# A change to a kernel

A Trainium2 kernel in Tile. Each change is traced through the code before it is run; then its result is given, and at the end why.

## The inputs

From the reference program:

~~~python
D_MODEL = 1024
BATCH = 1
SEQ = 256
DEPTH = 2
HEAD_DIM = 64
GDN_WIDTH = 3 * D_MODEL // 8
CONV_WIDTH = D_MODEL // 4
FOX_WIDTH = D_MODEL - GDN_WIDTH - CONV_WIDTH
MIX_WIDTH = GDN_WIDTH + CONV_WIDTH + FOX_WIDTH
GDN_HEADS = GDN_WIDTH // HEAD_DIM
FOX_HEADS = FOX_WIDTH // HEAD_DIM
GDN_SHORT_CONV = 4
GDN_CHUNK = 64
CONV_KERNEL = 31
FOX_BLOCK = 128
FFN_DENSE = ((8 * D_MODEL // 3 + 127) // 128) * 128
N_EXPERTS = 8
TOP_K = 2
FFN_EXPERT = 7 * D_MODEL // 2
MOE_BLOCK = 128
N_DENSE = (DEPTH + 1) // 2
N_MOE = DEPTH // 2
DEEPNORM_ALPHA = (2 * DEPTH) ** 0.25
DEEPNORM_BETA = (8 * DEPTH) ** -0.25
LN_EPS = 1e-5
NORM_EPS = 1e-6
IN_SIZES = (GDN_WIDTH, GDN_WIDTH, GDN_WIDTH, GDN_HEADS, GDN_HEADS, GDN_WIDTH,
            2 * CONV_WIDTH,
            FOX_WIDTH, FOX_WIDTH, FOX_WIDTH, FOX_HEADS)
IN_COLS = sum(IN_SIZES)
DEPTH_2 = 1
CHUNK = 64
Q_BLOCK = 128
A_HEADS = 8
A_HEAD_DIM = 64
A_WIDTH = A_HEADS * A_HEAD_DIM
IDX_HEADS = 4
IDX_DIM = 64
TOPK_MAX = 256
def setup_inputs(seed=0):
    out = dict(first_inputs(seed))
    for name, value in second_inputs(seed + 1).items():
        if name != "x":
            out[name + "_2"] = value
    return out
def setup_inputs(seed=0):
    import zlib
    import numpy as np
    out = dict(_drawn_inputs(seed))
    spreads = {}
    factors = {'gdn_norm_w': 3.026,
     'cnv_dw_b': 3.656,
     'cnv_ln_g': 3.473,
     'cnv_ln_b': 7.7,
     'ffn1_norm_2': 4.639,
     'mix_norm_2': 3.427,
     'a_q_gain_2': 8.0,
     'a_k_gain_2': 8.0,
     'ssm_lambda_re_2': 64.0,
     'ssm_lambda_im_2': 27.8,
     'ssm_log_dt_2': 30.232,
     'ssm_b_re_2': 39.816,
     'ssm_b_im_2': 40.448,
     'ssm_c_re_2': 40.36,
     'ssm_c_im_2': 39.4,
     'mem_norm_2': 8.0,
     'm_q_gain_2': 8.0,
     'm_k_gain_2': 8.0,
     'ffn2_norm_2': 7.118,
     'final_norm_2': 7.762,
     'rel_bias_2': 4.414}
    for name, (base, spread) in spreads.items():
        noise = np.random.default_rng([zlib.crc32(name.encode()), seed]).standard_normal(out[name].shape)
        drawn = base * np.exp(spread * noise) if base else spread * noise
        out[name] = jnp.asarray(drawn.astype(out[name].dtype))
    for name, factor in factors.items():
        out[name] = (out[name] * factor).astype(out[name].dtype)
    return out
~~~

## The kernel

This version passes the check below. Parts that the changes do not touch are left out, as marked.

~~~python
import math
from contextlib import ExitStack, contextmanager
import numpy as np
import concourse.bass as bass
import concourse.tile as tile
from concourse import mybir
F32 = mybir.dt.float32
F32R = mybir.dt.float32r
BF16 = mybir.dt.bfloat16
I32 = mybir.dt.int32
U32 = mybir.dt.uint32
AF = mybir.ActivationFunctionType
ALU = mybir.AluOpType
AX = mybir.AxisListType
LOGEXP, SILU, SIGMOID = "natural_log_exp_and_others", "silu_and_others", "sigmoid_and_others"
P = 128
D = 1024
KC = D // P
T = 256
# ... lines 20 to 30 left out
    same = (r // 64) == (c // 64)
# ... lines 32 to 70 left out
PCOLS2 = [("f1n", 8), ("mxn", 8), ("f2n", 8), ("men", 8), ("aqg", 1), ("akg", 1), ("mqg", 1), ("mkg", 1),
          ("sd", 2), ("lre", 8), ("lim", 8), ("ldt", 8), ("bre", 128), ("bim", 128), ("cre", 128), ("cim", 128)]
def offsets(cols):
    o, d = 0, {}
    for n, w in cols:
# ... lines 76 to 80 left out
class Net:
    def __init__(self, ctx, tc, A, dbg=None):
        self.tc, self.nc, self.A, self.ctx = tc, tc.nc, A, ctx
        self.dbg = dbg or {}
        nc = self.nc
        E = ctx.enter_context
        self.cp = E(tc.tile_pool(name="consts", bufs=1))
        self.raw = E(tc.tile_pool(name="raw", bufs=4))
        self.wp = E(tc.tile_pool(name="wp", bufs=3))
        self.ap = E(tc.tile_pool(name="act", bufs=1))
        self.dp = E(tc.tile_pool(name="dram", bufs=1, space=bass.MemoryType.DRAM))
# ... lines 92 to 103 left out
        self.bias_t, self.places = {}, [(self.raw, "raw")] * 4
        self.table(LOGEXP)
# ... lines 106 to 116 left out
    def bias(self, v):
        if v not in self.bias_t:
            t = self.cp.tile([P, 1], F32, name=f"bias{len(self.bias_t)}")
            self.nc.vector.memset(t, v)
            self.bias_t[v] = t
        return self.bias_t[v]
    def col1(self, n):
        o, w = OFF1[n]
        return self.p1[:, o:o + w]
    def col2(self, n):
        o, w = OFF2[n]
        return self.p2[:, o:o + w]
# ... lines 129 to 149 stand in the diff
        mm(out, lh, rl, start=False, stop=False, skip_group_check=True)
        mm(out, ll, rh, start=False, stop=stop, skip_group_check=True)
    @contextmanager
    def banks(self, **tags):
        with self.tc.tile_pool(name="ps", bufs=1, space=bass.MemoryType.PSUM) as pool:
            self.pp, self.tags = pool, tags
            yield
    def ps(self, tag, name):
        return self.pp.tile([P, 512], F32, name=f"{tag}_{name}", tag=tag, bufs=self.tags[tag])
    @staticmethod
    def weave(*gens):
        gens = [iter(g) for g in gens]
        while gens:
            for g in list(gens):
                try:
                    next(g)
                except StopIteration:
                    gens.remove(g)
# ... lines 168 to 176 stand in the diff
            wl = wl.rearrange("p (k c) -> p k c", k=8)
# ... lines 178 to 188 stand in the diff
            for t in range(2):
                for k in range(n):
                    s = slice(t * P, t * P + P)
                    self.mm3(ps[:, t, :cols], xh[:, k0 + k, s], xl[:, k0 + k, s], wh[:, k, :], wl[:, k, :],
                             k0 + k == 0 and t == 0, k0 + k == nk - 1)
            k0 += n
        return ps
    def proj_s(self, tag, src, xT, cols, sb):
        xh, xl = xT
        (wh, wl), = self.weights(src, 8 * cols)
        wh, wl = (w.rearrange("p (k c) -> p k c", c=cols) for w in (wh, wl))
        ps = self.ps("a", "pS")
        for k in range(8):
            self.mm3(ps[:cols, :T], wh[:, k, :], wl[:, k, :], xh[:, k, :], xl[:, k, :], k == 0, k == 7)
        self.nc.scalar.activation(sb, ps[:cols, :T], AF.Copy)
        ps = self.ps(tag, "pSt").rearrange("p (t n) -> p t n", t=2)
        for t in range(2):
            self.nc.tensor.transpose(ps[:, t, :cols], sb[:, t * P:t * P + P], self.ident[:cols, :cols])
        return ps[:, :, :cols]
    def split_t(self, tag, x, hl, kcs, gains=None, src0=0):
# ... lines 209 to 212 left out
        for b in range(0, len(kcs), step):
# ... lines 214 to 219 left out
            if gains is None:
                k0, n = sub[0], len(sub)
                src = ps[:, :n].rearrange("p k t n -> p k (t n)")
                nc.scalar.activation(hi[:, k0:k0 + n, :], src, AF.Copy)
                nc.vector.tensor_tensor(lo[:, k0:k0 + n, :], src, hi[:, k0:k0 + n, :].bitcast(F32), op=ALU.subtract)
            else:
                for i, kc in enumerate(sub):
                    src = ps[:, i].rearrange("p t n -> p (t n)")
                    g = gains[:, kc:kc + 1]
                    nc.scalar.activation(hi[:, kc, :], src, AF.Copy, scale=g)
                    nc.vector.scalar_tensor_tensor(lo[:, kc, :], src, g, hi[:, kc, :].bitcast(F32),
                                                   op0=ALU.mult, op1=ALU.subtract)
    def new_xT(self):
        return (self.ap.tile([P, 8, T], F32R, name="xTh"), self.ap.tile([P, 8, T], F32R, name="xTl"))
    def load_rows(self, t, name, r0, n):
        src = self.A[name]
        self.nc.gpsimd.dma_start(t[:, :n, :], bass.AP(tensor=src.tensor, offset=src.offset + r0 * D,
# ... lines 237 to 242 left out
    def sigmoid(self, t, src):
        S = self.nc.scalar
        S.activation(t, src, AF.Exp, scale=-1.0)
        S.activation(t, t, AF.Ln, bias=self.bias(1.0))
        return S.activation(t, t, AF.Exp, scale=-1.0)
    def table(self, name, after=None):
        if after is None:
            self.nc.scalar.preload_act_table_set(name)
        else:
            with self.tc.issue_after(after.ins):
                self.nc.scalar.preload_act_table_set(name)
    def ffn(self, fp, s1, s3, s2, xT, evac, spare=iter(())):
        nc = self.nc
        nj = F1 // 256
        acc = [self.ps("acc", f"acc{i}") for i in range(4)]
        def up(j):
            p1 = self.proj_a(s1(j), xT)
            p3 = self.proj_a(s3(j), xT)
            s = fp.tile([P, 2, T], F32, name="ffs", bufs=2)
            self.last = nc.scalar.activation(s, p1, AF.Silu)
# ... lines 263 to 265 left out
            nc.scalar.activation(hh, s, AF.Copy)
            nc.vector.tensor_tensor(hl, s, hh.bitcast(F32), op=ALU.subtract)
            return hh, hl
        def down(j, hh, hl):
            for k, (wh, wl) in enumerate(self.weights(s2(j))):
                for t in range(2):
                    for h in range(2):
                        ts, hs = slice(t * P, t * P + P), slice(h * 512, h * 512 + 512)
                        self.mm3(acc[2 * t + h], hh[:, k, ts], hl[:, k, ts], wh[:, hs], wl[:, hs],
# ... lines 275 to 285 left out
        self.table(LOGEXP, self.last)
        down(nj - 1, *prev)
        for t in range(2):
            for h in range(2):
                evac(t, h, acc[2 * t + h])
    def mixer1(self, l, x, xT):
        nc, A, ident = self.nc, self.A, self.ident
        V, S, PE = nc.vector, nc.scalar, nc.tensor
        wA, wB, wS = A["w_in_a"], A["w_in_b"], A["w_in_s"]
        mp = self.mp
        half = (slice(0, 64), slice(64, 128))
        def mm(out, lhsT, rhs, start=True, stop=True, **kw):
            PE.matmul(out, lhsT, rhs, start=bool(start), stop=bool(stop), skip_group_check=True, **kw)
# ... lines 299 to 303 left out
        ps = self.proj_s("g", wS[l], xT, 18, mp.tile([18, T], F32, name="projs", tag="rowf"))
# ... lines 305 to 308 left out
        S.activation(ay, ay, AF.Exp, scale=-1.0)
# ... lines 310 to 322 left out
        ps = self.ps("g", "cum").rearrange("p (t n) -> p t n", t=2)
# ... lines 324 to 335 left out
        ps = self.ps("g", "rows")
        for t in range(2):
            PE.transpose(ps[:18, t * P:t * P + P], cum[:, t, 0:18], ident)
        S.activation(rowf, ps[:18, :T], AF.Copy)
        S.activation(rows[:, 0, :], ps[:18, :T], AF.Copy)
        V.tensor_tensor(rows[:, 1, :], rowf, rows[:, 0, :].bitcast(F32), op=ALU.subtract)
# ... lines 342 to 346 left out
        V.tensor_tensor(kdc, gl, gc, op=ALU.subtract)
# ... lines 348 to 350 left out
        def conv4(out, ps, ct):
            w = cw[:, ct * 4:ct * 4 + 4]
            S.activation(out, ps, AF.Copy, scale=w[:, 3:4])
# ... lines 354 to 357 left out
        def pair_in(p):
            psj = self.proj_a(wA[l, p], xT)
# ... lines 360 to 365 left out
        E = {}
# ... lines 367 to 382 left out
        def pair_front(p):
            kq = kqs[p]
            sg = mp.tile([P, 2, T], F32, name="sg", bufs=3)
            S.activation(sg, kq, AF.Square)
# ... lines 387 to 412 left out
            for i in range(2):
# ... lines 414 to 418 left out
                S.activation(lb[:, 4 * p + 2 * i:4 * p + 2 * i + 2].rearrange("p i r c -> p (i r c)"), pl, AF.Copy)
# ... lines 420 to 431 left out
        def invert32(p):
# ... lines 433 to 454 left out
            for q in (0, 64):
# ... lines 456 to 458 left out
                S.activation(x5[hi], px[hi], AF.Copy)
            yield
            pu = self.ps("g", "u64")[:, :P].rearrange("p (i n) -> p i n", i=4)
            for q in (0, 64):
# ... lines 463 to 465 left out
                S.activation(tu[lo, :, 32:64], pu[lo], AF.Copy)
            yield
        def token_k(p):
# ... lines 469 to 472 left out
            pv = ps[:, :T].rearrange("p (t h d) -> p t h d", t=2, h=2)
            for dst, co in ((kbg[p], bege), (kd[p], kdc)):
                V.tensor_tensor(dst.rearrange("p t (h d) -> p t h d", h=2), pv,
# ... lines 476 to 495 left out
        def solve(p):
# ... lines 497 to 507 left out
            S.activation(ut[:, :, p * P:p * P + P], pu[:, :T].rearrange("p (t n) -> p t n", t=2), AF.Copy)
            for c in range(2):
                S.activation(wT[:, p, :].rearrange("p (t n) -> p t n", t=2)[:, :, half[c]],
                             pw[c][:, :P].rearrange("p (t n) -> p t n", t=2), AF.Copy)
# ... lines 512 to 517 left out
        def spare(c):
            names = TILES_A[2 * c:2 * c + 2]
            ps = self.proj_a(wA[l, c][:, :1024 * len(names)], xT, tiles=len(names))
            for i, n in enumerate(names):
                if n[0] == "v":
                    value(ps[:, i, :], int(n[1]))
                else:
                    S.activation({"b": glu[:, 0:2], "a": glu[:, 2:4], "f": foxqk[:, 0:3], "g": foxqk[:, 3:6]}[n[0]][:, int(n[1]), :],
                                 ps[:, i, :], AF.Copy)
# ... lines 527 to 537 left out
        def fox():
# ... lines 539 to 541 left out
            ps = self.proj_b(wB[l, 0], xT)
            S.activation(fv[:, :, 0:256], ps, AF.Copy)
            yield
            ps = self.proj_b(wB[l, 1], xT)
            S.activation(fv[:, :, 256:384], ps[:, :, 0:128], AF.Copy)
            S.activation(gate[:, :, 0:128], ps[:, :, 128:256], AF.Copy)
            yield
            for t in range(2):
# ... lines 550 to 552 left out
                pr = mp.tile([P, 6, T], F32, name="fp")
                for hs in ((0, 2), (1, 3), (4,), (5,)):
# ... lines 555 to 565 left out
                    V.tensor_tensor(sx[:, 3, hv], cc[:, t, hv], sx[:, 3, hv], op=ALU.subtract)
# ... lines 567 to 572 left out
                for h0 in (0, 2, 4):
# ... lines 574 to 578 left out
                    S.activation(pT[h0][:, :, :t + 1, :], pt[:, :, :t + 1, :], AF.Copy)
# ... lines 580 to 597 left out
        def scan():
# ... lines 599 to 603 left out
            for j in range(4):
# ... lines 605 to 607 left out
                if j:
                    pv = self.ps("g", "ws")
                    for p in range(3):
                        mm(pv[r, p * P:p * P + P], wT[:, p, cs], st[:, p, :])
                    V.tensor_tensor(ut[r, t, :], ut[r, t, :], pv[r, :384], op=ALU.subtract)
# ... lines 613 to 633 left out
                S.activation(o_sb[r, t, :], po[r, :384], AF.Copy)
                yield
        cv, csq = mp.tile([P, 2, T], F32, name="ccv"), glu[:, 0:2, :]
        def conv():
# ... lines 638 to 659 left out
            S.activation(csq, cv, AF.Square)
# ... lines 661 to 673 left out
        def gates():
            gsg = late[3]
            ps = self.proj_b(wB[l, 2], xT)
            S.activation(gate[:, :, 128:384], ps, AF.Copy)
# ... lines 678 to 684 left out
        mT = self.new_xT()
        for c in range(2):
            g = msc[:, 3 + c:4 + c]
            S.activation(mT[0][:, 3 + c, :], cv[:, c, :], AF.Copy, scale=g)
            V.scalar_tensor_tensor(mT[1][:, 3 + c, :], cv[:, c, :], g, mT[0][:, 3 + c, :].bitcast(F32),
                                   op0=ALU.mult, op1=ALU.subtract)
        self.split_t("f", mixed, mT, range(5, 8), gains=msc, src0=3)
        for t in range(2):
            sq = late[3][:, t, :]
            S.activation(sq, o_sb[:, t, :], AF.Square)
            rs = mp.tile([P, 6], F32, name="ors", bufs=2)
            V.tensor_reduce(rs, sq.rearrange("p (h d) -> p h d", h=6), axis=AX.X, op=ALU.add)
            self.rsqrt(rs, rs, 1.0 / 64, 1e-6)
            V.tensor_tensor(sq.rearrange("p (h d) -> p h d", h=6), gate[:, t, :].rearrange("p (h d) -> p h d", h=6),
                            rs[:, :, None].to_broadcast([P, 6, 64]), op=ALU.mult)
            V.tensor_tensor(mixed[:, t, 0:384], sq, o_sb[:, t, :], op=ALU.mult)
        self.dump(f"mixed{l}", mixed)
        self.dump(f"cv{l}", cv)
        self.split_t("g", mixed, mT, range(0, 3), gains=msc, src0=0)
        r, st = x, self.new_stats()
        for c in range(4):
            ps = self.proj_b(A["w_out"][l, c], mT)
# ... lines 707 to 713 left out
    def layer_norm_T(self, tag, r, st, rows, n=4, silu=False):
        nc = self.nc
        mv, rs = self.ap.tile([P, 2, 2], F32, name="bnmv"), self.ap.tile([P, 2], F32, name="bnrs")
        for t in range(2):
            nc.vector.bn_aggr(out=mv[:, t, :], in_=st[:, t, :n, :])
        last = self.rsqrt(rs, mv[:, :, 1], 1.0, 1e-5)
        if silu:
            self.table(SILU, last)
        xT = self.new_xT()
        for h in range(2):
            s = slice(h * 512, h * 512 + 512)
            for t in range(2):
                nc.vector.scalar_tensor_tensor(r[:, t, s], r[:, t, s], mv[:, t, 0:1], rows[:, 0, s], op0=ALU.subtract, op1=ALU.mult)
# ... lines 727 to 729 left out
    def layer_norm_x(self, r, st, rows):
        nc = self.nc
        mv, rs = self.ap.tile([P, 2, 2], F32, name="bnmv"), self.ap.tile([P, 2], F32, name="bnrs")
        self.table(LOGEXP, nc.scalar.activation(rs, st[:, :, 0, 0], AF.Copy))
        for t in range(2):
            nc.vector.bn_aggr(out=mv[:, t, :], in_=st[:, t, :2, :])
        self.rsqrt(rs, mv[:, :, 1], 1.0, 1e-5)
        for t in range(2):
            nc.vector.scalar_tensor_tensor(r[:, t, :], r[:, t, :], mv[:, t, 0:1], rows[:, 0, :], op0=ALU.subtract, op1=ALU.mult)
# ... lines 739 to 741 left out
        xT = self.new_xT()
# ... lines 743 to 745 left out
        A, nc = self.A, self.nc
# ... lines 747 to 753 left out
    def moe(self, fp, x, xT):
        nc, A, ident = self.nc, self.A, self.ident
        V, S, PE = nc.vector, nc.scalar, nc.tensor
        ps = self.proj_s("t", A["router"], xT, NE, fp.tile([NE, T], F32, name="projs"))
# ... lines 758 to 769 left out
        ps = self.ps("t", "pos").rearrange("p (t n) -> p t n", t=2)
# ... lines 771 to 778 left out
        for t in range(2):
            S.activation(xh[:, t, :], x[:, t, :], AF.Copy)
            V.tensor_tensor(xl[:, t, :], x[:, t, :], xh[:, t, :].bitcast(F32), op=ALU.subtract)
# ... lines 782 to 785 left out
        def gather(e, g):
            g += [fp.tile([P, 8, 2 * P], F32R, name=f"xe{c}{e // 2 % 2}") for c in "hl"]
            for k in range(8):
                pg = self.ps("t", "gat").rearrange("p (a n) -> p a n", a=2)
                for a, src in enumerate((xh, xl)):
                    for t in range(2):
                        PE.matmul(pg[:, a, :], src[:, t, k * P:k * P + P], oh[:, t, e:e + 2, :],
                                  start=t == 0, stop=t == 1, skip_group_check=True)
                S.activation(g[0][:, k, :], pg[:, 0, :], AF.Copy)
                self.last = V.tensor_copy(g[1][:, k, :], pg[:, 1, :])
                yield
        def up(e, b, xe):
            o = slice((e % 2) * P, (e % 2) * P + P)
            pp = []
            for nm in ("moe_w1", "moe_w3"):
                ps = self.ps("a", "up")
                k0 = 0
                for c in range(2):
                    for wh, wl in self.weights(A[nm][e, b, c]):
                        for k in range(2):
                            s = slice(k * 512, k * 512 + 512)
                            self.mm3(ps, xe[0][:, k0, o], xe[1][:, k0, o], wh[:, s], wl[:, s], k0 == 0, k0 == 7)
                            k0 += 1
                pp.append(ps)
            s = fp.tile([P, 512], F32, name="mos", bufs=2)
            self.last = S.activation(s, pp[0], AF.Silu)
            V.tensor_tensor(s, s, pp[1], op=ALU.mult)
            return s
        def down(e, b, s, py):
# ... lines 815 to 819 left out
            S.activation(hh, ptv, AF.Copy)
            V.tensor_tensor(hl, ptv, hh.bitcast(F32), op=ALU.subtract)
            k = 0
            for c in range(2):
                for wh, wl in self.weights(A["moe_w2"][e, 2 * b + c]):
                    for h in range(2):
                        hs = slice(h * 512, h * 512 + 512)
                        self.mm3(py[h], hh[:, k, :], hl[:, k, :], wh[:, hs], wl[:, hs], b == 0 and k == 0, b == 6 and k == 3)
                    k += 1
        def combine(e, py):
            yh, yl = fp.tile([P, 2, D], F32R, name="y").rearrange("p a n -> a p n")
            for h in range(2):
                hs = slice(h * 512, h * 512 + 512)
                S.activation(yh[:, hs], py[h], AF.Copy)
                V.tensor_tensor(yl[:, hs], py[h], yh[:, hs].bitcast(F32), op=ALU.subtract)
            for t in range(2):
                for h in range(2):
# ... lines 837 to 840 left out
                    V.scalar_tensor_tensor(acc[:, t, hs], pc, gt[:, t, e:e + 1], acc[:, t, hs], op0=ALU.mult, op1=ALU.add)
        def places(e):
# ... lines 843 to 848 left out
            S.activation(ohT, pt, AF.Copy)
# ... lines 850 to 855 left out
        V.tensor_tensor(g[:, 0], m8[:, :, 1], m8[:, :, 0], op=ALU.subtract)
        self.table(SILU, S.activation(g[:, 1], g[:, 0], AF.Exp))
# ... lines 858 to 863 left out
        acc = x
        with self.tc.issue_after(self.last.ins):
            V.tensor_scalar(acc, x, ALPHA, None, op0=ALU.mult)
        steps, nxt = iter(()), []
        for e in range(NE):
            py = None
            for b in range(7):
                if (e, b) == (0, 1) or (e > 1 and e % 2 == 0 and b == 0):
                    more = [(fp, f"early{i}") for i in range(3)] + [(fp, "rows"), (self.ap, "xTh"), (self.ap, "xTl")] if not e else []
                    self.places = more + self.places + spares[1 - e // 2 % 2]
                if e % 2 and e + 1 < NE and b == 4:
                    self.places = [p for p in self.places if p not in spares[1 - e // 2 % 2]]
# ... lines 876 to 879 left out
                if prev is not None:
                    down(*prev)
                    if prev[1] == 6:
                        combine(prev[0], prev[3])
                next(steps, None)
                if e % 2 == 0 and b == 6:
                    ohT = places(e)
                if b == 0:
                    py = [self.ps("y", "y0"), self.ps("y", "y1")]
                prev = (e, b, s, py)
            if e % 2 and e + 1 < NE:
                for _ in steps:
# ... lines 892 to 899 stand in the diff
        mxf, mxi = fp.tile([P, 1], F32, name="mxf"), fp.tile([P, 1], I32, name="mxi")
        V.tensor_reduce(mxf, pc[:, :NE], axis=AX.X, op=ALU.max)
        V.tensor_copy(mxi, mxf)
        most = nc.values_load(mxi[0:1, 0:1], min_val=0, max_val=T)
        with self.tc.If(most > P):
            ecur = fp.tile([P, 1], F32, name="ecur")
            V.memset(ecur, 0.0)
            with self.tc.For_i(0, NE, 1) as e:
                one = fp.tile([P, 2, NE], F32, name="one")
                V.tensor_scalar(one[:, 0, :], iota[:, :NE], ecur, None, op0=ALU.is_equal)
                V.tensor_scalar(ecur, ecur, 1.0, None, op0=ALU.add)
                pe, ge = fp.tile([P, 2], F32, name="pe"), fp.tile([P, 2], F32, name="ge")
                for dst, src in ((pe, pos), (ge, gt)):
                    for t in range(2):
                        V.tensor_tensor(one[:, 1, :], one[:, 0, :], src[:, t, :], op=ALU.mult)
# ... lines 915 to 926 left out
                for k in range(8):
                    pg = self.ps("t", "g2")
                    for i in range(4):
                        src = (xh, xl)[i // 2].bitcast(F32)
                        PE.matmul(pg[:, :P], src[:, i % 2, k * P:k * P + P], o2[:, i % 2, :], start=i == 0, stop=i == 3)
                    V.tensor_copy(x2[:, k, :], pg[:, :P])
                y2 = fp.tile([P, D], F32, name="y2", tag="y")
                for b in range(7):
                    pp = []
                    for nm in ("moe_w1", "moe_w3"):
                        ps = self.ps("a", "up2")
                        for c in range(2):
                            w = self.raw.tile([P, 2048], F32, name="raw")
# ... lines 940 to 942 left out
                        pp.append(ps)
                    s2 = fp.tile([P, 512], F32, name="mos", bufs=2)
# ... lines 945 to 951 left out
                    for c in range(2):
                        w = self.raw.tile([P, 2048], F32, name="raw")
                        nc.sync.dma_start(w, A["moe_w2"][bass.ds(e, 1), 2 * b + c].rearrange("o p n -> (o p) n"))
                        for h in range(2):
                            py = self.ps("a", "y2")
                            hs = slice(h * 512, h * 512 + 512)
                            for k in range(2):
                                PE.matmul(py, h2[:, 2 * c + k, :], w[:, k * 1024 + h * 512:k * 1024 + h * 512 + 512], start=k == 0, stop=k == 1)
                            if b + c == 0:
                                V.tensor_scalar(y2[:, hs], py, g2, None, op0=ALU.mult)
                            else:
                                V.scalar_tensor_tensor(y2[:, hs], py, g2, y2[:, hs], op0=ALU.mult, op1=ALU.add)
                for t in range(2):
                    for h in range(2):
                        hs = slice(h * 512, h * 512 + 512)
# ... lines 967 to 973 stand in the diff
        xn = tp.tile([P, 2, D], F32, name="rmsx")
        for t in range(2):
            nc.scalar.activation(xn[:, t, :], x[:, t, :], AF.Square, accum_out=ss[:, t:t + 1])
        last = self.rsqrt(ss, ss, 1.0 / D, 1e-6)
        if silu:
            self.table(SILU, last)
        for t in range(2):
            nc.vector.tensor_scalar(xn[:, t, :], x[:, t, :], ss[:, t:t + 1], None, op0=ALU.mult)
        xT = self.new_xT()
        self.split_t(tag, xn, xT, range(8), gains=gains)
        return xT
    def ffn2(self, fp, i, x, final=None):
        A, nc = self.A, self.nc
        xT = self.rms_T("a", fp, x, self.col2(f"f{i}n"), silu=True)
        r = x
        def evac(t, h, ps):
            s = slice(h * 512, h * 512 + 512)
            nc.vector.scalar_tensor_tensor(r[:, t, s], ps, 0.5, x[:, t, s], op0=ALU.mult, op1=ALU.add)
# ... lines 992 to 1005 stand in the diff
        nc.vector.scalar_tensor_tensor(out, pv, gain, sq[:, :w], op0=ALU.mult, op1=ALU.mult)
    def discretize(self):
        nc, A = self.nc, self.A
        V, S = nc.vector, nc.scalar
        self.p2 = self.cp.tile([P, N2], F32, name="p2")
        nc.gpsimd.dma_start(self.p2, A["pcol2"])
        c2 = self.col2
        self.mag = self.cp.tile([P, 8], F32, name="mag")
        def sm(name):
            return self.cp.tile([P, 8], F32, name=name)
        lr, li = c2("lre"), c2("lim")
        dt, th, k, r, sn, cs, t1, t2 = (sm(f"s5_{i}") for i in range(8))
        S.activation(dt, c2("ldt"), AF.Exp)
# ... lines 1019 to 1033 left out
        self.table(LOGEXP, S.activation(cs, t1, AF.Sin))
        am, ai, den, fr, fi = (sm(f"s5_{i}") for i in range(8, 13))
        V.tensor_tensor(am, self.mag, cs, op=ALU.mult)
        V.tensor_scalar(am, am, -1.0, None, op0=ALU.add)
        V.tensor_tensor(ai, self.mag, sn, op=ALU.mult)
        V.tensor_tensor(t1, lr, lr, op=ALU.mult)
        V.tensor_tensor(t2, li, li, op=ALU.mult)
        V.tensor_tensor(den, t1, t2, op=ALU.add)
        V.reciprocal(den, den)
        V.tensor_tensor(t1, am, lr, op=ALU.mult)
        V.tensor_tensor(t2, ai, li, op=ALU.mult)
        V.tensor_tensor(fr, t1, t2, op=ALU.add)
        V.tensor_tensor(fr, fr, den, op=ALU.mult)
        V.tensor_tensor(t1, ai, lr, op=ALU.mult)
        V.tensor_tensor(t2, am, li, op=ALU.mult)
        V.tensor_tensor(fi, t1, t2, op=ALU.subtract)
# ... lines 1050 to 1061 stand in the diff
        kept = self.keep(tp)
        c2 = self.col2
        cs, sn, fr, fi = self.s5
        mem, xn = tp.tile([P, 2, D], F32, name="mem"), tp.tile([P, D], F32, name="memsq")
        nc.gpsimd.dma_start(mem, A["mem"])
        ss = tp.tile([P, 2], F32, name="memss")
        for t in range(2):
            last = S.activation(xn, mem[:, t, :], AF.Square, accum_out=ss[:, t:t + 1])
        self.table(LOGEXP, last)
        self.rsqrt(ss, ss, 1.0 / D, 1e-6)
        for t in range(2):
            V.tensor_scalar(mem[:, t, :], mem[:, t, :], ss[:, t:t + 1], None, op0=ALU.mult)
        yield
        mT = tuple(tp.tile([P, 8, T], F32R, name=f"memT{i}") for i in range(2))
# ... lines 1076 to 1086 stand in the diff
        nc.gpsimd.dma_start(bk, A["buckets"])
        ps = self.ps("a", "bv")
        PE.matmul(ps[:8, :], rb, bk, start=True, stop=True)
        bv = tp.tile([8, 512], F32, name="bv")
        V.tensor_copy(bv, ps[:8, :])
        self.biasd = self.dp.tile([8, T * 513], F32, name="biasd")
        for t in range(2):
            d = P * (1 - t)
            nc.gpsimd.dma_start(bass.AP(tensor=self.biasd.tensor, offset=self.biasd.offset + t * P * 513 + d, ap=[[T * 513, 8], [513, P], [1, 383]]),
                                bv[:, None, d:d + 383].to_broadcast([8, P, 383]))
        yield
        bre, bim = (c2(n).rearrange("p (s c) -> p s c", c=16) for n in ("bre", "bim"))
        frb, fib = (f[:, :, None].to_broadcast([P, 8, 16]) for f in (fr, fi))
        bb = tp.tile([P, 2, 8, 2, 16], F32, name="bb")
        V.memset(bb, 0.0)
        V.memset(self.cT, 0.0)
        t3, t4 = tp.tile([P, 8, 16], F32, name="t3s"), tp.tile([P, 8, 16], F32, name="t4s")
        for i, (p, q, op) in enumerate(((bre, bim, ALU.subtract), (bim, bre, ALU.add))):
# ... lines 1105 to 1109 left out
        for i in range(2):
            for hf in range(2):
                ps = self.ps("a", "bbT")
                PE.transpose(ps[:, :P], bb[:, i, 4 * hf:4 * hf + 4].rearrange("p s g c -> p (s g c)"), ident)
                V.tensor_copy(self.bbT[:, i, hf, :], ps[:, :P])
            yield
        cre, cim = (c2(n).rearrange("p (s c) -> p s c", c=16) for n in ("cre", "cim"))
        for g in range(2):
            pr = slice(g * 64, g * 64 + 64)
            V.tensor_copy(self.cT[pr, 0, :, g * 16:g * 16 + 16], cre[pr])
            V.tensor_scalar(self.cT[pr, 1, :, g * 16:g * 16 + 16], cim[pr], -1.0, None, op0=ALU.mult)
        tb = tp.tile([P, 2, 8, T], F32, name="tb")
# ... lines 1122 to 1126 left out
        e1, e2 = tp.tile([P, 8, P], F32, name="e1"), tp.tile([P, 8, P], F32, name="e2")
        n = 2
        while n < T:
            h = n // 2
            ch, sh = ct[:, :, h:h + 1], stb[:, :, h:h + 1]
            cn, sn_ = ct[:, :, n:n + 1], stb[:, :, n:n + 1]
            V.tensor_tensor(e1[:, :, 0:1], ch, ch, op=ALU.mult)
            V.tensor_tensor(e2[:, :, 0:1], sh, sh, op=ALU.mult)
            V.tensor_tensor(cn, e1[:, :, 0:1], e2[:, :, 0:1], op=ALU.subtract)
            V.scalar_tensor_tensor(sn_, ch, 2.0, sh, op0=ALU.mult, op1=ALU.mult)
            m = n - 1
            cb, sb = cn.to_broadcast([P, 8, m]), sn_.to_broadcast([P, 8, m])
            for dst, p, q, op in ((ct, cb, sb, ALU.subtract), (stb, sb, cb, ALU.add)):
                V.tensor_tensor(e1[:, :, :m], ct[:, :, 1:n], p, op=ALU.mult)
                V.tensor_tensor(e2[:, :, :m], stb[:, :, 1:n], q, op=ALU.mult)
                V.tensor_tensor(dst[:, :, n + 1:2 * n], e1[:, :, :m], e2[:, :, :m], op=op)
            n *= 2
# ... lines 1144 to 1156 stand in the diff
        def mm(out, lhsT, rhs, start=True, stop=True, **kw):
            PE.matmul(out, lhsT, rhs, start=bool(start), stop=bool(stop), skip_group_check=True, **kw)
        ki, qi = mp.tile([P, T], F32, name="ki"), mp.tile([P, 2, T], F32, name="qi")
        ka, qa = mp.tile([P, T], F32, name="ka"), mp.tile([P, 4, T], F32, name="qa")
        qm, us = mp.tile([P, 2, T], F32, name="qm"), mp.tile([P, 2, T], F32, name="us")
        drop = mp.tile([P, 2, T], F32, name="drop")
        nc.gpsimd.dma_start(drop, A["limit"])
        dropb = mp.tile([P, 2, T], BF16, name="dropb")
        ps = self.proj_a(wA[2], xT)
        S.activation(us, ps, AF.Copy)
        ps = self.proj_a(wA[0], xT)
        S.activation(ki, ps[:, 0, :], AF.Copy)
        self.norm_heads(mp, ps[:, 1:2, :], 1, c2("akg"), ka)
        ps = self.proj_a(wA[1], xT)
        S.activation(qi, ps, AF.Copy)
        ps = self.proj_s("g", A["w2_in_s"], xT, 68, mp.tile([68, T], F32, name="projs"))
# ... lines 1173 to 1175 left out
        def queries():
            for c in range(2):
                ps = self.proj_a(wA[3 + c], xT)
                self.norm_heads(mp, ps, 2, c2("aqg"), qa[:, 2 * c:2 * c + 2, :].rearrange("p c t -> p (c t)"))
            ps = self.proj_a(wA[5], xT)
            self.norm_heads(mp, ps, 2, c2("mqg"), qm.rearrange("p c t -> p (c t)"))
# ... lines 1182 to 1203 left out
        def states():
            for hf in range(2):
                py = self.ps("f", "ssy")
                for s1 in (0, 2):
# ... lines 1208 to 1211 left out
                    for s0 in range(2):
                        r = slice((s1 + s0) * 32, (s1 + s0) * 32 + 32)
                        pp = self.ps("f", "bu").rearrange("p (i n) -> p i n", i=2)
                        for i in range(2):
                            mm(pp[:, i, :], self.bbT[r, i, hf, :], us[r, hf, :])
# ... lines 1217 to 1220 left out
                    V.tensor_tensor(z[:, 1], b[1][:, 0], b[0][:, 1], op=ALU.subtract)
# ... lines 1222 to 1229 left out
                    V.tensor_tensor(z[:, 0], b[0][:, 0], b[1][:, 1], op=ALU.subtract)
                    V.tensor_tensor(z[:, 1], b[1][:, 0], b[0][:, 1], op=ALU.add)
                    for s0 in range(2):
                        k = (s1 + s0) * 32
                        for i in range(2):
                            mm(py[k:k + 32, :T], self.cT[:, i, 4 * hf + s1 + s0, :], z[:, i, s0, :], start=i == 0, stop=i == 1,
                               tile_position=(0, k))
                    yield
                V.scalar_tensor_tensor(ys[:, hf, :], us[:, hf, :], c2("sd")[:, hf:hf + 1], py[:, :T], op0=ALU.mult, op1=ALU.add)
                yield
        def gelu():
            u = mp.tile([P, 2, 2, T], F32, name="bu0")[:, 0]
            S.activation(u, ys, AF.Square)
# ... lines 1243 to 1247 left out
            self.last = S.activation(u, u, AF.Exp, scale=-1.0)
            V.tensor_tensor(ys, ys, u, op=ALU.mult)
            return split(("qi", "drop"), ys, 2)
        def split(tags, src, n):
            hl = tuple(mp.tile([P, n, T], F32R, name=f"{t}s", tag=t) for t in tags)
            S.activation(hl[0], src, AF.Copy)
            V.tensor_tensor(hl[1], src, hl[0].bitcast(F32), op=ALU.subtract)
            return hl
        def softmax(out, lgt, nh, scale):
            sx = mp.tile([P, 3, 8], F32, name="sx", bufs=2)
            for dst, src in lgt():
                V.tensor_reduce(sx[:, 0, dst], src, axis=AX.X, op=ALU.max)
# ... lines 1260 to 1263 left out
            for h in range(nh):
                last = S.activation(out[:, h, :], out[:, h, :], AF.Copy, scale=sx[:, 2, h:h + 1])
            return last
        om = mp.tile([P, 2, T], F32, name="om")
        def memory(t):
# ... lines 1269 to 1271 left out
            for h in range(4):
                r = half[h % 2]
                mm(pp[h % 2][:, (h // 2) * T:(h // 2) * T + T], qm[r, h // 2, ts], self.mkT[r, h // 2, :])
            yield
            pv = [q.rearrange("p (h n) -> p h n", h=2) for q in pp]
            self.last3 = softmax(lgt, lambda h=None: [(slice(o, 4, 2), pv[o]) for o in range(2)] if h is None else pv[h % 2][:, h // 2, :], 4, 0.125)
            yield
            po = self.ps("g", "mo")
            for o in range(2):
# ... lines 1281 to 1285 left out
                S.activation(pT, pt.rearrange("p (i n) -> p i n", i=4), AF.Copy)
                for i in range(2):
                    h = 2 * i + o
                    for m in range(2):
                        mm(po[half[o], i * P:i * P + P], self.mv[:, m, h * 64:h * 64 + 64], pT[:, 2 * i + m, :], start=m == 0, stop=m == 1)
# ... lines 1291 to 1293 left out
        def attend(t):
# ... lines 1295 to 1312 left out
            for m in range(t + 1):
                for h in range(0, 8, 4):
# ... lines 1315 to 1317 left out
                    S.activation(pT[:, m, h:h + 4, :], pt, AF.Copy)
# ... lines 1319 to 1323 left out
            pv = po.rearrange("p (c n) -> p c n", c=4)
            self.last2 = S.activation(oT[0][:, :, ts], pv, AF.Copy)
            V.tensor_tensor(oT[1][:, :, ts], pv, oT[0][:, :, ts].bitcast(F32), op=ALU.subtract)
            yield
        G = [mp.tile([P, 2, D], F32, name=f"gate{b}") for b in range(3)]
        def gates():
            for b in (2, 1, 0):
                for c in range(4):
                    ps = self.proj_b(A["w2_in_g"][4 * b + c], xT)
                    S.activation(G[b][:, :, c * 256:c * 256 + 256], ps, AF.Copy)
# ... lines 1334 to 1341 left out
        done = [i.ins for i in (self.last, self.last2, self.last3)]
# ... lines 1343 to 1350 left out
        def opened(b):
            with after(*done):
                for h in range(2):
                    s = slice(h * 512, h * 512 + 512)
                    self.last = S.activation(G[b][:, :, s], G[b][:, :, s], AF.Sigmoid)
            done[:] = [self.last.ins]
        def branch(lhs, src, evac):
            parts = self.weights(src)
            for t in range(2):
                for h in range(2):
                    ts, hs = slice(t * P, t * P + P), slice(h * 512, h * 512 + 512)
                    acc = self.ps("f", "br")
                    for k, (wh, wl) in enumerate(parts):
                        self.mm3(acc, lhs[0][:, k, ts], lhs[1][:, k, ts], wh[:, hs], wl[:, hs], k == 0, k == 1)
                    evac(t, hs, acc)
        def glu_b(t, hs, ps):
            sb = mp.tile([P, 512], F32, name="nhsq", bufs=2)
            with after(*done):
                self.last = S.activation(sb, ps, AF.Sigmoid)
# ... lines 1370 to 1374 left out
        done[:] = [self.last.ins]
        opened(0)
        self.table(LOGEXP, self.last)
# ... lines 1378 to 1381 left out
        mT = None
        for h in range(2):
            hs = slice(h * 512, h * 512 + 512)
            acc = [self.ps("g", "br") for _ in range(2)]
            for i, (wh, wl) in enumerate(self.weights(A["w_o_a"][h])):
                for t in range(2):
                    ts = slice(t * P, t * P + P)
                    for k in range(2):
                        ws = slice(k * 512, k * 512 + 512)
                        self.mm3(acc[t], oT[0][:, 2 * i + k, ts], oT[1][:, 2 * i + k, ts], wh[:, ws], wl[:, ws],
                                 i + k == 0, i + k == 2)
            for t in range(2):
                V.tensor_tensor(G[0][:, t, hs], G[0][:, t, hs], acc[t], op=ALU.mult)
                V.tensor_tensor(G[0][:, t, hs], G[0][:, t, hs], G[2][:, t, hs], op=ALU.add)
            mT = mT or self.new_xT()
            self.split_t("g", G[0], mT, range(4 * h, 4 * h + 4), src0=4 * h)
        r = x
        for c in range(4):
            ps = self.proj_b(A["w2_out"][c], mT)
# ... lines 1401 to 1403 left out
    def finish(self, tp, x, out):
        nc = self.nc
        rows = tp.tile([P, 2, D], F32, name="rows")
        self.load_rows(rows, "fin", 0, 1)
        ss = tp.tile([P, 2], F32, name="rmss", bufs=2)
        y = tp.tile([P, 2, D], F32, name="rmsx")
        for t in range(2):
            nc.scalar.activation(y[:, t, :], x[:, t, :], AF.Square, accum_out=ss[:, t:t + 1])
# ... lines 1412 to 1419 left out
def pack_b(w, cols=256):
    s, n, c = w.shape[:-2], len(w.shape) - 2, w.shape[-1]
    k = w.shape[-2] // P
    w = w.reshape(s + (k, P, c // cols, cols))
    w = w.transpose(tuple(range(n)) + (n + 2, n + 1, n, n + 3))
    return np.ascontiguousarray(w).reshape(s + (c // cols, P, k * cols))
# ... lines 1426 to 1438 left out
def pack_first(I):
# ... lines 1440 to 1446 left out
    cols = {}
    for l in range(2):
# ... lines 1449 to 1451 left out
        cols[f"rowp{l}"] = np.broadcast_to(rowp, (P, 24))
        cols[f"cw{l}"] = cw.reshape(4, 9, P).transpose(2, 1, 0).reshape(P, 36)
        cols[f"mix{l}"] = chan(I["mix_scale"][l], 8)
        cols[f"gnw{l}"] = np.concatenate([I["gdn_norm_w"][l]] * 2)[:, None]
        cols[f"dww{l}"] = I["cnv_dw_w"][l].reshape(31, 2, P).transpose(2, 1, 0).reshape(P, 62)
        cols[f"dwb{l}"] = chan(I["cnv_dw_b"][l], 2)
        cols[f"clg{l}"] = chan(I["cnv_ln_g"][l], 2)
        cols[f"clb{l}"] = chan(I["cnv_ln_b"][l], 2)
    out["pcol1"] = np.ascontiguousarray(np.concatenate([cols[n] for n, _ in PCOLS1], 1))
# ... lines 1461 to 1474 left out
def pack_second(I):
# ... lines 1476 to 1480 left out
    out["mem"] = np.ascontiguousarray(I["mem_2"][0].reshape(2, P, D).transpose(1, 0, 2))
    out["mem_k"] = pack_a(I["w_mem_kv_2"][0][:, :256])[0]
    out["mem_v"] = pack_b(I["w_mem_kv_2"][0][:, 256:])[0]
# ... lines 1484 to 1491 left out
    cols = {"f1n": chan(I["ffn1_norm_2"][0], 8), "f2n": chan(I["ffn2_norm_2"][0], 8),
            "mxn": chan(I["mix_norm_2"][0], 8), "men": chan(I["mem_norm_2"][0], 8), "sd": chan(I["ssm_d_2"][0], 2)}
    for n, m in (("aqg", "a_q_gain_2"), ("akg", "a_k_gain_2"), ("mqg", "m_q_gain_2"), ("mkg", "m_k_gain_2")):
        cols[n] = np.concatenate([I[m][0]] * 2)[:, None]
    cols["lre"], cols["lim"] = (chan(I[n][0].reshape(-1), 8) for n in ("ssm_lambda_re_2", "ssm_lambda_im_2"))
    cols["ldt"] = chan(np.repeat(I["ssm_log_dt_2"][0], 64), 8)
    for n, m in (("bre", "ssm_b_re_2"), ("bim", "ssm_b_im_2")):
        cols[n] = I[m][0].reshape(8, P, 16).transpose(1, 0, 2).reshape(P, 128)
    for n, m in (("cre", "ssm_c_re_2"), ("cim", "ssm_c_im_2")):
        cols[n] = I[m][0].transpose(0, 2, 1).reshape(8, P, 16).transpose(1, 0, 2).reshape(P, 128)
    out["pcol2"] = np.ascontiguousarray(np.concatenate([cols[n] for n, _ in PCOLS2], 1))
    return out
def build(tc, A, out):
    with ExitStack() as ctx:
        net = Net(ctx, tc, A)
        nc = tc.nc
        def pool(name):
            return tc.tile_pool(name=name, bufs=1)
        x = net.ap.tile([P, 2, D], F32, name="x")
        nc.sync.dma_start(x, A["x"])
        net.discretize()
        with net.banks(a=2, g=4, f=2), pool("mix0") as net.mp:
            r, st = net.mixer1(0, x, net.to_T("g", x))
        with net.banks(a=4, acc=4), pool("ffn0") as fp:
            rows = net.load_rows(fp.tile([P, 2, D], F32, name="rows"), "ln_mix", 0, 2)
            xT = net.layer_norm_T("a", r, st, rows, silu=True)
            r, st = net.residual_ffn1(fp, 0, r, xT, net.prepare2(fp))
        with net.banks(a=2, g=4, f=2), pool("mix1") as net.mp:
            rows = net.load_rows(net.mp.tile([P, 2, D], F32, name="rows", tag="lb"), "ln_ffn", 0, 2)
            xT = net.layer_norm_T("g", r, st, rows, 2)
            r, st = net.mixer1(1, r, xT)
# ... lines 1523 to 1535 stand in the diff
            x = net.mixer2(x)
        with net.banks(a=4, acc=4), pool("ffn2") as fp:
            x = net.ffn2(fp, 2, x)
            net.finish(fp, x, out)
def kernel(**inputs):
    import concourse.bacc as _bacc
    from concourse.bass_utils import run_bass_kernel_spmd as _run
    I = {k: np.asarray(v) for k, v in inputs.items()}
    arrays = {**pack_first(I), **pack_second(I)}
    arrays["x"] = np.ascontiguousarray(I["x"][0].reshape(2, P, D).transpose(1, 0, 2))
    nc = _bacc.Bacc("TRN2", target_bir_lowering=False, num_devices=1)
    feeds, A = {}, {}
    for name, a in arrays.items():
        a = np.ascontiguousarray(a)
        feeds[f"in_{name}_dram"] = a
        A[name] = nc.dram_tensor(f"in_{name}_dram", a.shape, mybir.dt.from_np(a.dtype), kind="ExternalInput").ap()
# ... lines 1552 to 1556 left out
~~~

## The check

Each version is built for the chip and then run in the instruction-level simulator with its race detector on. The run must end, and the outputs must be finite and agree with the reference within bounds. A version can fail by a data race, a semaphore race, a deadlock, NaN or inf, wrong values, a read of memory that it has not written, or a refusal by the build. The simulator fills memory that was never written with NaN and refuses most reads of bytes that still belong to an earlier tile. Tile gives a tile its slot at its first write; tiles of one tag take their slots in the order in which the code first writes them, while other ready work may be reordered; a deadlock over slots is found when the kernel is built.

## Change 1, to the kernel above

~~~diff
--- before.py
+++ after.py
@@ -129,21 +129,22 @@
     def dump(self, name, ap):
         if name in self.dbg:
             self.nc.gpsimd.dma_start(self.dbg[name], ap)
-    def weights(self, src, n=2048):
-        nc = self.nc
+    def load(self, src, n=2048):
         pool, tag = self.places.pop(0)
         self.places.append((pool, tag))
         raw = pool.tile([P, 2048], F32, name="raw", tag=tag, bufs=4 if tag == "raw" else 1)
-        nc.sync.dma_start(raw[:, :n], src)
-        parts = []
-        for o in range(0, n, 1024):
-            m = min(1024, n - o)
-            wh = self.wp.tile([P, 1024], F32R, name="wh")
-            nc.scalar.activation(wh[:, :m], raw[:, o:o + m], AF.Copy)
-            wl = self.wp.tile([P, 1024], F32R, name="wl")
-            nc.vector.tensor_tensor(wl[:, :m], raw[:, o:o + m], wh[:, :m].bitcast(F32), op=ALU.subtract)
-            parts.append((wh[:, :m], wl[:, :m]))
-        return parts
+        self.nc.sync.dma_start(raw[:, :n], src)
+        return raw
+    def part(self, raw, o=0, m=1024):
+        nc = self.nc
+        wh = self.wp.tile([P, 1024], F32R, name="wh")
+        nc.scalar.activation(wh[:, :m], raw[:, o:o + m], AF.Copy)
+        wl = self.wp.tile([P, 1024], F32R, name="wl")
+        nc.vector.tensor_tensor(wl[:, :m], raw[:, o:o + m], wh[:, :m].bitcast(F32), op=ALU.subtract)
+        return wh[:, :m], wl[:, :m]
+    def weights(self, src, n=2048):
+        raw = self.load(src, n)
+        return [self.part(raw, o, min(1024, n - o)) for o in range(0, n, 1024)]
     def mm3(self, out, lh, ll, rh, rl, start, stop):
         mm = self.nc.tensor.matmul
         mm(out, lh, rh, start=start, stop=False, skip_group_check=True)
@@ -168,9 +169,9 @@
     def emit(self, *gens):
         for g in gens:
             self.weave(g)
-    def proj_a(self, src, xT, tiles=2):
+    def proj_a(self, src, xT, tiles=2, parts=None):
         xh, xl = xT
-        parts = self.weights(src, 1024 * tiles)
+        parts = parts or self.weights(src, 1024 * tiles)
         ps = self.ps("a", "pA").rearrange("p (t n) -> p t n", t=2)
         for t, (wh, wl) in enumerate(parts):
             wh = wh.rearrange("p (k c) -> p k c", k=8)
@@ -178,11 +179,11 @@
             for k in range(8):
                 self.mm3(ps[:, t, :], wh[:, k, :], wl[:, k, :], xh[:, k, :], xl[:, k, :], k == 0, k == 7)
         return ps
-    def proj_b(self, src, xT, cols=256, nk=8):
+    def proj_b(self, src, xT, cols=256, nk=8, parts=None):
         xh, xl = xT
         ps = self.ps("a", "pB").rearrange("p (t n) -> p t n", t=2)
         k0 = 0
-        for wh, wl in self.weights(src, nk * cols):
+        for wh, wl in parts or self.weights(src, nk * cols):
             wh = wh.rearrange("p (k c) -> p k c", c=cols)
             wl = wl.rearrange("p (k c) -> p k c", c=cols)
             n = wh.shape[1]
@@ -892,8 +893,10 @@
                     pass
                 xe = nxt
         down(*prev)
+        self.places = [(fp, "early2"), (self.ap, "xTl")]
+        mem = self.memory_load(fp, ("early0", "early1"))
+        self.places = [(self.raw, "raw")] * 4
         combine(prev[0], prev[3])
-        self.places = [(self.raw, "raw")] * 4
         pc = self.ps("t", "cnt")
         for t in range(2):
             PE.matmul(pc[:, :NE], self.ones, sel[:, t, :], start=t == 0, stop=t == 1)
@@ -967,7 +970,7 @@
                         py = self.ps("a", "y2")
                         PE.matmul(py, oT2[:, t, :], y2[:, hs], start=True, stop=True)
                         V.tensor_tensor(acc[:, t, hs], acc[:, t, hs], py, op=ALU.add)
-        return acc
+        return acc, mem
     def rms_T(self, tag, tp, x, gains, silu=False):
         nc = self.nc
         ss = tp.tile([P, 2], F32, name="rmss", bufs=2)
@@ -992,14 +995,12 @@
         w, o = A[f"ffn{i}_in"], A[f"ffn{i}_out"]
         self.ffn(fp, lambda j: w[j], lambda j: w[11 + j], lambda j: o[j], xT, evac)
         return r
-    def norm_heads(self, tp, ps, n, gain, out, tag="g"):
+    def norm_heads(self, tp, ps, n, gain, out, tag="g", sq="nhsq"):
         nc = self.nc
         w = n * T
         pv = ps.rearrange("p c t -> p (c t)")
-        sq = tp.tile([P, 512], F32, name="nhsq", bufs=2)
-        last = nc.scalar.activation(sq[:, :w], pv, AF.Square)
-        if tag == "a":
-            self.table(LOGEXP, last)
+        sq = tp.tile([P, 512], F32, name=sq, bufs=2)
+        nc.scalar.activation(sq[:, :w], pv, AF.Square)
         p2 = self.ps(tag, "nh")
         nc.tensor.matmul(p2[:, :w], self.C["one64"], sq[:, :w], start=True, stop=True)
         self.rsqrt(sq[:, :w], p2[:, :w], 1.0 / 64, 1e-6)
@@ -1050,12 +1051,28 @@
         V.tensor_tensor(fi, fi, den, op=ALU.mult)
         self.s5 = cs, sn, fr, fi
     def keep(self, tp):
-        t = tp.tile([P, 2048], F32, name="kept")
-        bbT, cT, mkT, mv = (t[:, i * 512:i * 512 + 512] for i in range(4))
-        self.bbT = bbT.rearrange("p (i h n) -> p i h n", i=2, h=2)
-        self.cT = cT.rearrange("p (i s c) -> p i s c", i=2, s=8)
-        self.mkT, self.mv = mkT.rearrange("p (c t) -> p c t", c=2), mv.rearrange("p (t n) -> p t n", t=2)
+        t = tp.tile([P, 1024], F32, name="kept")
+        self.bbT = t[:, :512].rearrange("p (i h n) -> p i h n", i=2, h=2)
+        self.cT = t[:, 512:].rearrange("p (i s c) -> p i s c", i=2, s=8)
         return t
+    def keep_mem(self, tp, **kw):
+        t = tp.tile([P, 1024], F32, name="keptm", **kw)
+        self.mkT, self.mv = t[:, :512].rearrange("p (c t) -> p c t", c=2), t[:, 512:].rearrange("p (t n) -> p t n", t=2)
+        return t
+    def memory_load(self, fp, tags):
+        mT = [fp.tile([P, 8, T], F32R, name="memT", tag=t) for t in tags]
+        for i in range(2):
+            self.nc.gpsimd.dma_start(mT[i], self.memd[i])
+        raw = [self.load(self.A[n]) for n in ("mem_k", "mem_v")]
+        return mT, raw, [self.part(raw[0]), self.part(raw[0], 1024), self.part(raw[1])]
+    def memory_keys(self, fp, mT, raw, parts):
+        kept = self.keep_mem(fp, tag="y")
+        ps = self.proj_a(None, mT, parts=parts[:2])
+        self.norm_heads(fp, ps, 2, self.col2("mkg"), self.mkT.rearrange("p c t -> p (c t)"), "t", "mos")
+        ps = self.proj_b(None, mT, parts=[parts[2], self.part(raw[1], 1024)])
+        self.nc.scalar.activation(self.mv, ps, AF.Copy)
+        self.memk = self.dp.tile([P, 1024], F32, name="memk")
+        self.nc.gpsimd.dma_start(self.memk, kept)
     def prepare2(self, tp):
         nc, A, ident = self.nc, self.A, self.ident
         V, S, PE = nc.vector, nc.scalar, nc.tensor
@@ -1076,11 +1093,9 @@
         for k in range(0, 8, 2):
             self.split_t("a", mem, mT, range(k, k + 2), gains=c2("men"), src0=k)
             yield
-        ps = self.proj_a(A["mem_k"], mT)
-        self.norm_heads(tp, ps, 2, c2("mkg"), self.mkT.rearrange("p c t -> p (c t)"), "a")
-        yield
-        ps = self.proj_b(A["mem_v"], mT)
-        S.activation(self.mv, ps, AF.Copy)
+        self.memd = [self.dp.tile([P, 8, T], F32R, name=f"memd{i}") for i in range(2)]
+        for i in range(2):
+            nc.gpsimd.dma_start(self.memd[i], mT[i])
         yield
         rb, bk = tp.tile([32, 8], F32, name="rb"), tp.tile([32, 512], F32, name="bk")
         nc.gpsimd.dma_start(rb, A["rel_bias"])
@@ -1144,13 +1159,14 @@
             yield
         self.rot = self.dp.tile([P, 2, 8, T], F32, name="rot")
         nc.gpsimd.dma_start(self.rot, tb)
-        self.kept = self.dp.tile([P, 2048], F32, name="kept")
+        self.kept = self.dp.tile([P, 1024], F32, name="kept")
         nc.gpsimd.dma_start(self.kept, kept)
     def mixer2(self, x):
         nc, A, ident = self.nc, self.A, self.ident
         V, S, PE = nc.vector, nc.scalar, nc.tensor
         mp, c2 = self.mp, self.col2
         nc.gpsimd.dma_start(self.keep(mp), self.kept)
+        nc.gpsimd.dma_start(self.keep_mem(mp), self.memk)
         xT = self.rms_T("g", mp, x, c2("mxn"))
         wA = A["w2_in_a"]
         half = (slice(0, 64), slice(64, 128))
@@ -1523,13 +1539,14 @@
         with net.banks(a=4, y=2, t=2), pool("moe") as fp:
             rows = net.load_rows(fp.tile([P, 2, D], F32, name="rows"), "ln_mix", 2, 2)
             xT = net.layer_norm_T("t", r, st, rows)
-            r = net.moe(fp, r, xT)
+            r, mem = net.moe(fp, r, xT)
             rows = net.load_rows(fp.tile([P, 2, D], F32, name="rows"), "ln_ffn", 2, 2)
             st = net.new_stats()
             for t in range(2):
                 for h in range(2):
                     nc.vector.bn_stats(out=st[:, t, h, :], in_=r[:, t, h * 512:h * 512 + 512])
             x = net.layer_norm_x(r, st, rows)
+            net.memory_keys(fp, *mem)
         with net.banks(a=4, acc=4), pool("ffn1") as fp:
             x = net.ffn2(fp, 1, x)
         with net.banks(a=2, g=4, f=2), pool("mix2") as net.mp:
~~~

### Trace

1. Hunks in diff order.
- `weights` splits into `load` (place rotation, sync DMA) and `part` (one `wh`/`wl` pair from `wp`, bufs=3).
- `proj_a` and `proj_b` gain `parts=`.
- `moe`: after the last `down`, `memory_load` uses fp tags `early0`, `early1`, `early2` and ap tag `xTl`. The `places` reset moves ahead of `combine`, and the return becomes a pair.
- `norm_heads`: a `sq` name argument; the table load for tag "a" is dropped.
- `keep` shrinks to 1024 columns. New: `keep_mem`, `memory_load`, `memory_keys`, DRAM `memk`.
- `prepare2`: the key and value projections become two stores into DRAM `memd0/1`; one yield fewer.
- `kept` in DRAM is 1024 wide; `mixer2` loads `kept` and `memk`.
- `build` unpacks the pair and calls `memory_keys` after `layer_norm_x`.

2. Is `weights` unchanged? With n=2048 the comprehension gives o=0 and 1024, m=1024 each. With n=8*18=144 it gives one part of m=144, so `(wh, wl), =` still unpacks. With n=8*68=544 there is again one part. The pop, append and DMA precede the parts as before. Equivalent.

3. `prepare2` to `memd`. `mT` is two [P,8,T] F32R tiles, filled by `split_t` for k=0,2,4,6, two chunks each, so all eight are written. Then `nc.gpsimd.dma_start(self.memd[i], mT[i])` stores both to F32R DRAM tiles of the same shape. Is an F32R DMA legal there? The Trainium skill (DMA: Bandwidth & Descriptors) says that a float32r destination always counts as a cast and that casts need the GpSimd queue. Both the store and the reload are on `nc.gpsimd`. The values were already produced as F32R, so converting again should not move them. The names `memd0` and `memd1` are separate, as `bias{n}` names are in a bufs=1 pool.

4. The removed block in `prepare2`. Who still needs `mkT` and `mv` there? The stored `kept` now holds only `bbT` (2*2*128=512) and `cT` (512). `bbT` is filled by four `V.tensor_copy` of 128 columns; `cT` by `V.memset` and then copies. Thus all 1024 columns are written before the store. The dropped table preload served the `rsqrt` inside that block; the earlier `self.table(LOGEXP, last)` still precedes `self.rsqrt(ss, ...)`. The loop consuming `spare` is among lines 275 to 285, left out; a generator with one yield fewer leaves the data flow unchanged.

5. `memory_load` slots. `memT` tiles go to `early0` and `early1`: 8*256*4 = 8192 bytes, the same as a `raw` tile of 2048*4 placed in those tags during the expert loop. `load` pops `(fp, "early2")` for `mem_k`, then `(ap, "xTl")` for `mem_v`. `xTl` is [P,8,T] F32R, also 8192 bytes. No tag grows. The former occupants are expert weights, whose readers are the `part` conversions already emitted. After this, `places` is four `raw` entries.

6. `wp` has three slots each for `wh` and `wl`. `memory_load` makes exactly three parts: mem_k 0, mem_k 1024, mem_v 0. They wait for the last `down` matmuls, which depend on `s` and not on the following `combine`. Does anything claim a fourth slot before `memory_keys`? `combine` uses tag `y`; the count uses `ps("t")`; the fallback loop uses `self.raw.tile(...)` with direct F32 matmuls; `layer_norm_x` as printed calls no `weights`. In `memory_keys`, `proj_a` consumes parts 0 and 1 before the argument `self.part(raw[1], 1024)` is evaluated, so the fourth pair takes the slot of part 0, whose last readers are already in program order. PE reaches `proj_a` without needing the fourth part. No cycle.

7. Does `xTl` get a new tile while `raw[1]` still lives? `xT = self.new_xT()` appears shortly after `layer_norm_x`. If it belonged to `layer_norm_x`, a new `xTl` write would precede the read of `raw[1][:, 1024:]` and block if ScalarE or VectorE queued behind it. But `build` takes one value, `x = net.layer_norm_x(r, st, rows)`, and passes `x` on to `ffn2`, which builds its own transpose in `rms_T`. `build` also calls `net.to_T`, and the lone `new_xT` fits that helper, though its `def` is in lines left out. `ffn2` comes after `memory_keys`. No printed line blocks the slot.

8. The fallback block between load and use. `tc.If(most > P)` and its `For_i` allocate `ecur`, `one`, `pe`, `ge`, `y2` (tag "y"), `mos` and `raw`. Do any collide with `early0`–`early2` or `xTl`? None of the printed ones. Lines 915 to 926 and 945 to 951, which create `x2`, `o2` and `h2`, are left out and cannot be settled here. DMAs started before the block are tracked by Tile, whose loop back edge is a drain and barrier.

9. `memory_keys` operands. `keep_mem(fp, tag="y")` needs 4096 bytes; `y` is [P,2,D] F32R, 8192 bytes. The last holders of `y` (`combine`, `y2`) are read by earlier lines. `proj_a(None, mT, parts=parts[:2])`: each part rearranges to 8 by 128, and the list is truthy, so `src=None` is untouched. `proj_b`: two parts of 1024 give 4 chunks of 256 each, so k0 runs 0, 4, 8, with start at k=0 of t=0 and stop at 7. The shapes match the old calls.

10. PSUM. The `moe` banks are a=4, y=2, t=2. `proj_a` and `proj_b` use "a"; `norm_heads(..., "t", "mos")` uses "t". Writing "g" would have missed the dictionary, but "t" is passed. `sq` is [P,512], w=512, and `mos` is [P,512] with bufs=2. The final `scalar_tensor_tensor` reads one PSUM tensor `pv` and one SBUF tensor, within the Trainium skill's limit of one PSUM tensor input (PSUM page). `mv` is copied from PSUM by ScalarE into SBUF. Legal.

11. Activation tables: `layer_norm_x` calls `self.table(LOGEXP, ...)` before its `rsqrt`, and `memory_keys` follows with the same set. `ffn2` later requests SILU through `rms_T`.

12. `memk`: `mkT` fills columns 0–511 and `mv` 512–1023, so the store reads only written bytes. `mixer2` calls `self.keep_mem(mp)`, rebinding `mkT` and `mv` to the new tile, then loads `memk`. Thus `memory(t)` reads the reloaded copy, not the closed `moe` pool. The `mix2` pool holds 1024+1024 columns where it held 2048. `build` matches `return acc, mem`, and `mem` unpacks to `mT, raw, parts`.

13. Weighing: no fault follows from the printed lines. The riskiest new access is the long hold on `xTl` and the three `wp` pairs across the conditional block and `layer_norm_x`. It is closed by the fourth part being taken only after `proj_a`, and by `new_xT` next being needed in `ffn2`. The residue is the unseen tags of the fallback block. The forecast is a pass.

Verdict before the run: it passes the check (chance of passing: 83 in 100).

### Result

The version passed the check.

## Why change 1 passed

A near version deadlocked:

~~~text
DeadlockException: Deadlock detected!
Tile wh_15777 (needed by I-15778, InstActivation from kernel.py::141) is waiting for a slot of tag 'wh' (without tag= or offset=, a tile's tag is its name) of pool 'wp' (bufs=3); all of that tag's slots are held by wh_15151, wh_15155, wh_15159.
Tile raw_15298 (needed by I-15205, BassTileConditionalBlock from kernel.py::906) is waiting for a slot of tag 'raw' (without tag= or offset=, a tile's tag is its name) of pool 'raw' (bufs=4); only 1 of that tag's slots is held (by raw_15149), but this control-flow block can't start until as many are free as its body uses.
[cut]
~~~

From that version to this one:

~~~diff
--- before.py
+++ after.py
@@ -894,6 +894,7 @@
                 xe = nxt
         down(*prev)
+        self.places = [(fp, "early2"), (self.ap, "xTl")]
+        mem = self.memory_load(fp, ("early0", "early1"))
         self.places = [(self.raw, "raw")] * 4
-        mem = self.memory_load(fp, ("early0", "early1"))
         combine(prev[0], prev[3])
         pc = self.ps("t", "cnt")
~~~

The easiest place to break is the hold across `with self.tc.If(most > P):`. `memory_load` converts three of four weight halves, filling all three `wp` slots of `wh` and `wl`. The fourth half, the second of `mem_v`, stays in `raw[1]` until `memory_keys`, after the conditional block. The line that keeps this right is `self.places = [(fp, "early2"), (self.ap, "xTl")]`, which puts both loaded tiles outside the `raw` tag.

The near version reset `places` to `raw` first, so `load` took `raw` slots. Its message closes a cycle. The conditional block needs `raw` slots free while `raw_15149` holds one; that tile is likely `mem_v`. Its last readers are the subtraction that ends `part` and, before it, the conversion I-15778, which needs a `wh` slot. Those slots are held by `wh_15151`, `wh_15155`, `wh_15159`, likely the three early parts, released only by the matmuls of `memory_keys`, written after the block.

The deciding rule comes from the message: a control-flow block cannot start until as many slots are free as its body uses. The body's `self.raw.tile(...)` calls draw on that tag; no printed line of it takes `early2` or `xTl`. Found while building, the near version reaches no chip.

The trace in hindsight. The forecast was right. Steps 5, 6 and 8 decided it together: step 5 placed the weights in `early2` and `xTl`, step 6 counted three `wp` pairs, step 8 found no printed use of those tags in the block. 

What was missing is why the placement matters: the block must have its `raw` slots free before it starts, so a held `raw` tile whose last reader waits on slots freed only after the block would close a cycle. Step 8 listed `raw` among the body's tags without asking this.

Step 7 guessed that the lone `new_xT` belongs to `to_T`, and step 8 left the hidden body lines open. The pass settles that neither blocks the build.

To carry over. When a prefetch is moved ahead of a conditional block and consumed after it, check that the tiles held across the block leave as many slots of each tag free as the body uses, especially when a held tile's last reader waits on slots freed only after the block.
